# A change to a kernel

A Trainium2 kernel in Tile. Each change is traced through the code before it is run; then its result is given, and at the end why.

## The inputs

From the reference program:

~~~python
D_MODEL = 2048
BATCH = 1
SEQ = 256
DEPTH = 1
ATT_PATTERNS = ((128, 1), (512, 4), (2048, 16))
N_GROUPS_A = len(ATT_PATTERNS)
HEADS_PER_GROUP = 8
HEAD_DIM = 64
N_HEADS_A = N_GROUPS_A * HEADS_PER_GROUP
QKV_WIDTH_A = N_HEADS_A * HEAD_DIM
WIDTH_A = HEADS_PER_GROUP * HEAD_DIM
ATT_BLOCK = 128
N_REL_BUCKETS = 32
REL_MAX_DIST = 2048
NEG_INF = -1e30
CHUNK = 128
WIDTH_B = 768
N_GROUPS_B = 6
GROUP_B = WIDTH_B // N_GROUPS_B
WIDTH_C = 768
SSM_GROUP = 16
N_GROUPS_C = WIDTH_C // SSM_GROUP
SSM_STATE = 64
DT_MIN = 1e-3
DT_MAX = 1e-1
N_BRANCH = 3
D_FF = -(-8 * D_MODEL // (3 * 256)) * 256
ALPHA = (2 * DEPTH) ** 0.25
BETA = (8 * DEPTH) ** -0.25
IN_SPLIT = (QKV_WIDTH_A, QKV_WIDTH_A, QKV_WIDTH_A, 2 * WIDTH_B, WIDTH_C, N_BRANCH * D_MODEL)
IN_COLS = sum(IN_SPLIT)
kernel_name = 'hybrid_dilated_attn_gmlp_s5_deepnorm'
_first_inputs = setup_inputs
_narrow_inputs = setup_inputs
~~~

The reference program's inputs, by name, type and shape:

~~~text
x: float32 [1, 256, 2048]
w_in: float32 [1, 2048, 13056]
b_in: float32 [1, 13056]
rel_bias: float32 [32, 24]
sgu_ln_g: float32 [1, 768]
sgu_ln_b: float32 [1, 768]
w_s: float32 [1, 6, 128, 128]
b_s: float32 [1, 6, 128]
lam_re: float32 [1, 48, 64]
lam_im: float32 [1, 48, 64]
log_dt: float32 [1, 48]
b_re: float32 [1, 48, 64, 16]
b_im: float32 [1, 48, 64, 16]
c_re: float32 [1, 48, 16, 64]
c_im: float32 [1, 48, 16, 64]
d_skip: float32 [1, 768]
w_glu: float32 [1, 768, 768]
b_glu: float32 [1, 768]
w_pa: float32 [1, 512, 2048]
w_pb: float32 [1, 768, 2048]
w_pc: float32 [1, 768, 2048]
w_o: float32 [1, 2048, 2048]
ln1_g: float32 [1, 2048]
ln1_b: float32 [1, 2048]
w_ffn_in: float32 [1, 2048, 11264]
w_ffn_out: float32 [1, 5632, 2048]
ln2_g: float32 [1, 2048]
ln2_b: float32 [1, 2048]
~~~

## The kernel

This version passes the check below. Parts that the changes do not touch are left out, as marked.

~~~python
import math
from contextlib import ExitStack
import numpy as np
import concourse.bass as bass
import concourse.tile as tile
from concourse import mybir
from concourse._compat import with_exitstack
F32 = mybir.dt.float32
F32R = mybir.dt.float32r
I32 = mybir.dt.int32
AF = mybir.ActivationFunctionType
ALU = mybir.AluOpType
D = 2048
S = 256
H = 8
KD = D // 128
NF = 44
ALPHA = 2.0 ** 0.25
EPS = 1e-5
NEG = -1e30
L_TAB = 13 * 127
NJ = 24
C_UC, C_Q, C_K, C_G2, C_ZU, C_G01, C_GLU, C_DS = 0, 6, 18, 30, 46, 52, 84, 90
@with_exitstack
def hybrid_layer(ctx: ExitStack, tc: tile.TileContext, d: dict, out: bass.AP):
    nc = tc.nc
    const = ctx.enter_context(tc.tile_pool(name="const", bufs=1))
    sb = ctx.enter_context(tc.tile_pool(name="sb", bufs=1))
    psp = ctx.enter_context(tc.tile_pool(name="psp", bufs=1, space=bass.MemoryType.PSUM))
    dram = ctx.enter_context(tc.tile_pool(name="dram", bufs=1, space=bass.MemoryType.DRAM))
    V, A, G, T = nc.vector, nc.scalar, nc.gpsimd, nc.tensor
    RAW_BUFS, HL_BUFS, AHEAD = 4, 4, 3
    def bank(tag="mm"):
        return psp.tile([128, 512], F32, tag=tag, bufs=4, name=f"ps_{tag}")
    def tmp(n=512):
        if n <= 256:
            t = sb.tile([128, 256], F32, tag="t1", bufs=6, name="tmp1")
        else:
            t = sb.tile([128, 512], F32, tag="t2", bufs=6, name="tmp2")
        return t[:, :n]
    def s6(shape, dt, name):
        return sb.tile(shape, dt, tag="s6", bufs=11, name=name)
    def copy_split(hi, lo, src, scale=1.0):
        A.activation(hi, src, AF.Copy, scale=scale)
        if scale == 1.0:
            V.tensor_tensor(lo, src, hi.bitcast(F32), op=ALU.subtract)
        else:
            V.scalar_tensor_tensor(lo, src, scale, hi.bitcast(F32), op0=ALU.mult, op1=ALU.subtract)
    class Unit:
        def __init__(self, src, k, n, mm, post=None, before=None, uses=1, home=None, fence=False):
            self.src, self.k, self.n = src, k, n
            self.mm, self.post, self.before = mm, post, before
            self.uses, self.home, self.fence = uses, home, fence
    units = []
    marks = {}
    def wide_mm(ps, h, l, act, k0, js, total):
        for j in js:
            k = k0 + j
            a = act(k)
            last = k == total - 1
            T.matmul(ps, lhsT=h[:, j * 128:(j + 1) * 128], rhs=a, start=k == 0, stop=last)
            T.matmul(ps[:, 0:256], lhsT=l[:, j * 128:(j + 1) * 128], rhs=a[:, 0:256],
                     start=False, stop=last, skip_group_check=True)
    def wide(srcs, kk, act, post, before=None, st=None, only=None):
        st = {} if st is None else st
        total = kk * len(srcs)
        def mk(u):
            def mm(h, l):
                if u == 0:
                    st["ps"] = bank()
                wide_mm(st["ps"], h, l, act, u * kk, range(kk), total)
            return mm
        for u, src in enumerate(srcs):
            if only is None or u == only:
                last = u == len(srcs) - 1
                units.append(Unit(src, kk, 128, mk(u), (lambda: post(st["ps"])) if last else None,
                                  before if u == 0 else None))
    def quad(items, act, hook=None, homes=None):
        sts = [{} for _ in items]
        held = []
        for i, (srcs, post) in enumerate(items):
# ... lines 82 to 84 left out
            def mm(h, l, i=i):
                held.append((h, l))
                if i == 3:
                    for q in range(2):
                        for e in range(4):
                            hook(q, e)
                            if q == 0:
                                sts[e]["ps"] = bank()
                            wide_mm(sts[e]["ps"], *held[e], act, 0, range(4 * q, 4 * q + 4), 16)
                    hook(2, 0)
            units.append(Unit(srcs[0], 8, 128, mm, uses=0, home=homes[i], fence=True))
        for i, (srcs, post) in enumerate(items):
            wide(srcs, 8, act, post, st=sts[i], only=1)
    def tall_mm(ps, h, l, act, k0, kk, n, t, total):
        for j in range(kk):
            k = k0 + j
            a = act(k)
            hs, ls = h[:, j * n:(j + 1) * n], l[:, j * n:(j + 1) * n]
            ah, al = a[:, t * 128:(t + 1) * 128], a[:, 256 + t * 128:256 + (t + 1) * 128]
            T.matmul(ps[:, :n], lhsT=ah, rhs=hs, start=k == 0, stop=False)
            T.matmul(ps[:, :n], lhsT=ah, rhs=ls, start=False, stop=False)
            T.matmul(ps[:, :n], lhsT=al, rhs=hs, start=False, stop=k == total - 1)
    def tall(srcs, kk, n, act, post, before=None, late=None):
        st = {}
        total = kk * len(srcs)
        first_held = len(srcs) - HL_BUFS if late else len(srcs)
        held = []
        def mk(u):
            def mm(h, l):
                if u == 0:
                    st["ps"] = [bank(), bank()]
                if u < first_held:
                    for t in range(2):
                        tall_mm(st["ps"][t], h, l, act, u * kk, kk, n, t, total)
                    return
                held.append((h, l))
                if u == len(srcs) - 1:
                    for t in range(2):
                        for i, (hh, ll) in enumerate(held):
                            tall_mm(st["ps"][t], hh, ll, act, (first_held + i) * kk, kk, n, t, total)
                            late(t, i)
                        post(st["ps"], t)
            return mm
        for u, src in enumerate(srcs):
            last = u == len(srcs) - 1
            units.append(Unit(src, kk, n, mk(u), (lambda: post(st["ps"])) if last and not late else None,
                              before if u == 0 else None,
                              uses=1 if u < first_held else HL_BUFS if last else 0))
    tasks = []
    def spawn(gen, rate=1, first=False):
        tasks.append((gen, rate, first))
        return gen
    def step_tasks(first):
        for it in list(tasks):
            for _ in range(it[1] if it[2] == first else 0):
                try:
                    next(it[0])
                except StopIteration:
                    tasks.remove(it)
                    break
    deferred = []
    def later(fn):
        deferred.append([fn, 1])
    def run_deferred():
        for it in list(deferred):
            if it[1] == 0:
                deferred.remove(it)
                it[0]()
            else:
                it[1] -= 1
    def finish(g):
        for it in list(tasks):
            if it[0] is g:
                for _ in g:
                    pass
                tasks.remove(it)
    with tc.manual_schedule():
        xT = sb.tile([128, KD, 512], F32R, tag="t32", bufs=1, name="xT")
        raws, hl = {}, {}
        def raw_tile():
            return sb.tile([128, 1024], F32, tag="raw", bufs=RAW_BUFS, name="raw")
        def load(n):
            u = units[n]
            r = raw_tile()
            nc.sync.dma_start(r[:, :u.k * u.n], u.src)
            raws[n] = r
        def split_h(n):
            u = units[n]
            m = u.k * u.n
            if u.home:
                h, l = u.home()
            else:
                h = sb.tile([128, 1024], F32R, tag="wh", bufs=HL_BUFS, name="wh")
                l = sb.tile([128, 1024], F32R, tag="wl", bufs=HL_BUFS, name="wl")
            A.activation(h[:, :m], raws[n][:, :m], AF.Copy)
            hl[n] = (h, l)
        def split_l(n):
            m = units[n].k * units[n].n
            h, l = hl[n]
            V.tensor_tensor(l[:, :m], raws.pop(n)[:, :m], h[:, :m].bitcast(F32), op=ALU.subtract)
        pos = {}
        def advance(ahead):
            seq = pos["seq"]
            while True:
                m = pos["h"]
                if m < pos["load"] and seq[m][1] < pos["n"] + 1 + ahead and (
                        units[seq[m][0]].home or pos["live"] < HL_BUFS):
                    split_h(seq[m][0])
                    pos["h"] += 1
                    pos["live"] += 0 if units[seq[m][0]].home else 1
                elif not top_up():
                    break
        def top_up():
            seq = pos["seq"]
            if pos["load"] < len(seq) and pos["load"] - pos["l"] < RAW_BUFS:
                load(seq[pos["load"]][0])
                pos["load"] += 1
                return True
            return False
        def remainders():
            while pos["l"] < pos["h"]:
                split_l(pos["seq"][pos["l"]][0])
                pos["l"] += 1
                top_up()
        s5 = {}
        bcol = const.tile([128, 96], F32, name="bcol")
        ident = const.tile([128, 128], F32, name="ident")
        def actx(k):
            return xT[:, k, :]
        def wb(i):
            return [d["w_b"][i, :, u * 8:(u + 1) * 8, :].rearrange("p k c -> p (k c)") for u in range(2)]
        def add_bias(ps, col, dst, scale=1.0):
            t = tmp(256)
            A.activation(t, ps[:, 256:512], AF.Identity, bias=bcol[:, col:col + 1], scale=scale)
            if scale == 1.0:
                V.tensor_tensor(dst, ps[:, 0:256], t, op=ALU.add)
            else:
                V.scalar_tensor_tensor(dst, ps[:, 0:256], scale, t, op0=ALU.mult, op1=ALU.add)
        big = {}
        def post_uc(c):
            def post(ps):
                if c == 0:
                    big["uT"] = s6([128, 6, 256], F32, "uT")
                add_bias(ps, C_UC + c, big["uT"][:, c, :])
                if c == 5:
                    spawn(s5_block(0), 3)
                    spawn(tables())
            return post
        def post_qk(nm, c, col, scale):
            def post(ps):
                if c % 6 == 0:
                    big[nm, c // 6] = s6([128, 6, 256], F32, f"{nm}{c // 6}")
                add_bias(ps, col + c, big[nm, c // 6][:, c % 6, :], scale)
            return post
        def load_row(nm, g, n):
            def before():
                big["row"] = tmp(n)
                nc.sync.dma_start(big["row"], d[nm][g * n:(g + 1) * n].partition_broadcast(128))
            return before
        def post_v(g):
            def post(ps):
                bv = big["row"]
                for t in range(2):
                    if g == 0:
                        big["v", t] = s6([128, 1536], F32, f"v{t}")
                    V.tensor_tensor(big["v", t][:, g * 512:(g + 1) * 512], ps[t], bv, op=ALU.add)
                if g == 2:
                    marks["att"] = spawn(attention(), first=True)
            return post
        def before_z():
            big["z0"] = sb.tile([128, 16, 256], F32, tag="t16", bufs=1, name="z0")
        def post_zu(c):
            def post(ps):
                add_bias(ps, C_ZU + c, big["z0"][:, c, :])
            return post
        def z0v(t):
            return big["z0"][:, 6 + 3 * t:9 + 3 * t, :].rearrange("p a b -> p (a b)")
        def post_zv(g):
            def post(ps):
                for t in range(2):
                    A.activation(z0v(t)[:, g * 384:(g + 1) * 384], ps[t][:, :384], AF.Copy)
                if g == 1:
                    finish(marks["att"])
                    marks["gmlp"] = spawn(gmlp())
            return post
        def s5_setup():
            P = s5["P"]
            PI = sb.tile([128, NJ], I32, tag="s5i", bufs=1, name="s5i")
            keep = const.tile([128, 3, NJ, 2], F32, name="s5keep")
            bm = s6([128, 2, NJ, 32], F32, "bm")
            bb = s6([128, 2, NJ, 32], F32, "bb")
            tmpb = s6([128, 2, NJ, 32], F32, "bbt")
            nc.sync.dma_start(bm, d["b_s5"])
            s5["keep"] = keep
            free = list(range(39, 2, -1))
            lr, li, ldt = P[:, 0, :], P[:, 1, :], P[:, 2, :]
            def new():
                return P[:, free.pop(), :]
            pt = new()
            def ts(o, a, s1, s2, op0, op1=None):
                if op1 is None:
                    G.tensor_scalar(o, a, s1, None, op0=op0)
                else:
                    G.tensor_scalar(o, a, s1, s2, op0=op0, op1=op1)
            def tt(o, a, b, op):
                G.tensor_tensor(o, a, b, op=op)
            def stt(o, a, s, b, op0, op1):
                ts(pt, a, s, None, op0)
                tt(o, pt, b, op1)
            MAGIC = 12582912.0
# ... lines 295 to 325 left out
            for _ in range(4):
                yield
            s, c = new(), new()
            V.tensor_scalar(s, q, 1.0 / math.factorial(13), None, op0=ALU.mult)
            V.tensor_scalar(c, q, 1.0 / math.factorial(16), None, op0=ALU.mult)
            for n in (14, 12, 10, 8, 6, 4, 2):
                V.scalar_tensor_tensor(c, c, (-1.0) ** (n // 2) / math.factorial(n), q, op0=ALU.add, op1=ALU.mult)
                if n > 2:
                    V.scalar_tensor_tensor(s, s, (-1.0) ** ((n - 4) // 2) / math.factorial(n - 3),
                                           r if n == 4 else q, op0=ALU.add, op1=ALU.mult)
            yield
            cm, sn = new(), new()
            V.scalar_tensor_tensor(sn, c, 1.0, s, op0=ALU.add, op1=ALU.mult)
# ... lines 339 to 357 left out
            tt(ci, ci, n2, ALU.mult)
            s5["cm"] = s6([128, 2, NJ, 32], F32, "cm")
            nc.sync.dma_start(s5["cm"], d["c_s5"])
            for _ in range(3):
                yield
            bc = [128, NJ, 32]
            crb, cib = cr.unsqueeze(2).to_broadcast(bc), ci.unsqueeze(2).to_broadcast(bc)
            for e, (p, m, op) in ((G, (0, 1, ALU.subtract)), (V, (1, 0, ALU.add))):
                e.tensor_tensor(bb[:, p], bm[:, p], crb, op=ALU.mult)
                e.tensor_tensor(tmpb[:, p], bm[:, m], cib, op=ALU.mult)
                e.tensor_tensor(bb[:, p], bb[:, p], tmpb[:, p], op=op)
                yield
            yield
            bbT = s6([128, 6, 2, 128], F32, "bbT")
            for c3 in range(3):
                ps = bank("sd")
# ... lines 374 to 380 left out
        def s5_block(b):
            if b == 0:
                for g in [marks["s5"]]:
                    finish(g)
                cm = s5["cm"]
                A.activation(cm[:, 1].rearrange("p j h -> p (j h)"), cm[:, 1].rearrange("p j h -> p (j h)"),
                             AF.Copy, scale=-1.0)
            uT, bbT, keep = big["uT"], s5["bbT"], s5["keep"]
            X = sb.tile([128, NJ, 2, 128], F32, tag="x24", bufs=1, name="X")
            s5["X"] = X
            Xq = X.rearrange("p (c jj) r t -> p c jj r t", jj=4)
            for cp in range(3):
                for jj in range(4):
                    pq, p0 = bank("sd"), 32 * jj
                    for c2 in range(2):
                        for ri in range(2):
                            c = 2 * cp + c2
                            u = uT[p0:p0 + 32, c, :].rearrange("p (r i) -> p r i", r=4)
                            o = (c2 * 2 + ri) * 128
                            T.matmul(pq[:, o:o + 128], lhsT=bbT[p0:p0 + 32, c, ri, :],
                                     rhs=u[:, :, 32 * b:32 * b + 32],
                                     start=True, stop=True, tile_position=(p0, 0))
                    A.activation(Xq[:, 2 * cp:2 * cp + 2, jj], pq.rearrange("p (c r t) -> p c r t", c=2, r=2),
                                 AF.Copy)
                    if jj % 2:
                        yield
            t1 = sb.tile([128, NJ, 2], F32, tag="sc", bufs=2, name="t1")
            t2 = sb.tile([128, NJ, 2], F32, tag="sc", bufs=2, name="t2")
            st = keep[:, 2]
            def col(t):
                return (t % 4) * 32 + t // 4
            for t in range(128):
                if t == 0:
                    if b == 0:
                        continue
                    prev = st
                else:
                    prev = X[:, :, :, col(t - 1)]
                cur = X[:, :, :, col(t)]
                G.tensor_tensor(t1, keep[:, 0], prev, op=ALU.mult)
                G.tensor_tensor(t2, keep[:, 1], prev[:, :, ::-1], op=ALU.mult)
                G.tensor_tensor(cur, cur, t1, op=ALU.add)
                G.tensor_tensor(cur, cur, t2, op=ALU.add)
            if b == 0:
                G.tensor_copy(st, X[:, :, :, col(127)])
        def s5_out(b):
            uT, X, cm = big["uT"], s5["X"], s5["cm"]
            for c in range(6):
                ps = bank("sd")
                for jj in range(4):
                    j = 4 * c + jj
                    for ri in range(2):
                        T.matmul(ps[32 * jj:32 * jj + 32, 0:128], lhsT=cm[:, ri, j, :], rhs=X[:, j, ri, :],
                                 start=ri == 0, stop=ri == 1, tile_position=(0, 32 * jj))
                u = uT[:, c, :].rearrange("p (r i) -> p r i", r=4)[:, :, 32 * b:32 * b + 32]
                V.scalar_tensor_tensor(u, u, bcol[:, C_DS + c:C_DS + c + 1],
                                       ps[:, 0:128].rearrange("p (r i) -> p r i", r=4), op0=ALU.mult, op1=ALU.add)
                yield
            if b == 0:
                spawn(s5_block(1), 3)
            else:
                for c in range(6):
                    if c % 3 == 0:
                        big["yc", c // 3] = s6([128, 3, 512], F32R, f"yc{c // 3}")
                    y = big["yc", c // 3][:, c % 3, :]
                    A.activation(uT[:, c, :], uT[:, c, :], AF.Gelu_apprx_tanh)
                    copy_split(y[:, 0:256], y[:, 256:512], uT[:, c, :])
                    if c % 2:
                        yield
        def act_yc(k):
            return big["yc", k // 3][:, k % 3, :]
        def act_yc2(k):
            return big["yc2", k // 3][:, k % 3, :]
        def post_glu(c):
            def post(ps):
                if c % 3 == 0:
                    big["yc2", c // 3] = s6([128, 3, 512], F32R, f"yc2{c // 3}")
                s = tmp(256)
                add_bias(ps, C_GLU + c, s)
                A.activation(s, s, AF.Tanh, scale=0.5)
                def rest():
                    V.scalar_tensor_tensor(s, s, 1.0, big["uT"][:, c, :], op0=ALU.add, op1=ALU.mult)
                    y = big["yc2", c // 3][:, c % 3, :]
                    copy_split(y[:, 0:256], y[:, 256:512], s, 0.5)
                later(rest)
            return post
        def tables():
            rel = sb.tile([33, 24], F32, tag="rel", bufs=1, name="rel")
            nc.sync.dma_start(rel[0:32, :], d["rel"])
            V.memset(rel[32:33, :], 1.0)
            tb = s6([8, 12, 127], F32, "tb")
            tb2 = tmp(127)[0:8]
            oh = s6([33, 1524], F32, "oh")
            nc.sync.dma_start(oh, d["oh"][:, 0:1524])
            oh2 = tmp(127)[0:33]
            nc.sync.dma_start(oh2, d["oh"][:, 1524:1651])
            for _ in range(5):
                yield
            for blk in range(4):
                ps = bank("sd")
                n = 4 if blk < 3 else 1
                for i in range(n):
                    m = blk * 4 + i
                    g = 0 if m < 7 else 1 + (m - 7) % 2
                    src = oh[:, m * 127:(m + 1) * 127] if m < 12 else oh2
                    T.matmul(ps[0:8, i * 128:i * 128 + 127], lhsT=rel[:, g * 8:(g + 1) * 8], rhs=src,
                             start=True, stop=True)
                if blk < 3:
                    V.tensor_copy(tb[:, blk * 4:blk * 4 + n, :],
                                  ps[0:8].rearrange("p (a b) -> p a b", b=128)[:, :, 0:127])
                else:
                    V.tensor_copy(tb2, ps[0:8, 0:127])
            s1 = dram.tile([8, L_TAB], F32, name="tab1")
            s2 = dram.tile([8, 64, L_TAB], F32, name="tab2")
            nc.sync.dma_start(s1[:, 0:1524], tb.rearrange("p a b -> p (a b)"))
            nc.sync.dma_start(s1[:, 1524:1651], tb2)
            for _ in range(4):
                yield
            for h2 in range(4):
                nc.sync.dma_start(s2[2 * h2:2 * h2 + 2],
                                  s1[2 * h2:2 * h2 + 2].unsqueeze(1).to_broadcast([2, 64, L_TAB]))
                yield
            big["tab"] = s2
        def load_bias(h, t):
            bt = tmp()
            a = big["tab"][h]
            for rr in range(2):
                rq = 2 * t + rr
                for half, blk in ((0, 3 - rq), (1, 7 + 2 * (1 - rr))):
                    src = bass.AP(tensor=a.tensor, offset=a.offset + blk * 127 + 63,
                                  ap=[[L_TAB - 1, 64], [127, 4], [1, 64]])
                    nc.sync.dma_start(bt[rr * 64:(rr + 1) * 64, half * 256:half * 256 + 256]
                                      .rearrange("p (a b) -> p a b", a=4), src)
            return bt
        def attention():
            order = [(hp, e) for hp in range(4) for e in range(2)]
            big["ya"] = [s6([128, 2, 512], F32R, f"ya{i}") for i in range(2)]
            nxt = [load_bias(0, t) for t in range(2)]
            yield
            pT = [[big["z0"][:, 12 + 2 * t:14 + 2 * t, :].rearrange("p a b -> p (a b)") for t in range(2)], None]
            def values(hp):
                ya = bank("sd")
                for t in range(2):
                    for c in range(4):
                        g = max(0, c - 1)
# ... lines 526 to 531 left out
                y = big["ya"][hp // 2][:, hp % 2, :]
                copy_split(y[:, 0:256], y[:, 256:512], ya[:, 0:256])
            for n, (hp, e) in enumerate(order):
                if n and e == 0:
# ... lines 536 to 542 left out
                for t in range(2):
                    for g in range(3):
# ... lines 545 to 549 left out
                        else:
                            o = lg[t][:, 256:512].rearrange("p (a g i) -> p a g i", a=2, g=2)[:, :, g - 1, :]
                            T.matmul(o, lhsT=qa, rhs=ka[:, t * 128:(t + 1) * 128], start=True, stop=True)
                yield
                pn = [tmp(256), tmp(256)]
                sm = [sb.tile([128, 4], F32, tag="sm", bufs=4, name="sm") for _ in range(2)]
                for t in range(2):
                    V.tensor_tensor_reduce(p[t], lg[t], p[t], -1.0, 3.0e38, ALU.add, ALU.min, sm[t][:, 0:1])
                    A.activation(p[t], p[t], AF.Exp, bias=sm[t][:, 0:1], scale=-1.0, accum_out=sm[t][:, 1:2])
                for t in range(2):
                    V.reciprocal(sm[t][:, 2:3], sm[t][:, 1:2])
# ... lines 561 to 563 left out
                    V.tensor_scalar(p[t][:, 0:256], p[t][:, 0:256], sm[t][:, 2:3], None, op0=ALU.mult)
                yield
                pt = [bank("sd"), bank("sd")]
                for t in range(2):
# ... lines 568 to 570 left out
                if e == 1:
                    pT[1] = [tmp(), tmp()]
                for t in range(2):
                    A.activation(pT[e][t], pt[t], AF.Copy)
                yield
            values(3)
        def gmlp():
            row = [tmp(384) for _ in range(2)]
            big["gm"] = s6([128, 2, 768], F32, "gm")
            mask = tmp()
            wms = []
            for g in range(2):
# ... lines 583 to 586 left out
            def load_w(g):
                wms.append(tmp())
                nc.sync.dma_start(wms[g], d["ws"][g])
            for g in range(3):
                load_w(g)
            yield
            big["zu"] = s6([128, 6, 256], F32, "zu")
            zv = big["zv"] = s6([128, 2, 768], F32, "zv")
            for t in range(2):
                for g in range(2):
                    z = z0v(t)[:, g * 384:(g + 1) * 384]
                    V.tensor_tensor(z, z, row[g], op=ALU.add)
                yield
            for t in range(2):
                A.activation(zv[:, t, :], z0v(t), AF.Gelu_apprx_tanh)
            st = sb.tile([128, 2, 2, 6], F32, tag="sm2", bufs=1, name="st")
            mv = sb.tile([128, 2, 2], F32, tag="sm3", bufs=1, name="mv")
            rs = sb.tile([128, 2], F32, tag="sm4", bufs=1, name="rs")
            for i in range(2):
                A.activation(big["zu"][:, 3 * i:3 * i + 3, :], big["z0"][:, 3 * i:3 * i + 3, :], AF.Gelu_apprx_tanh)
            yield
            for t in range(2):
                for g in range(2):
                    V.bn_stats(st[:, t, g, :], zv[:, t, g * 384:(g + 1) * 384])
                V.bn_aggr(mv[:, t, :], st[:, t].rearrange("p a b -> p (a b)"))
                yield
            rstd(mv[:, :, 1], rs, 2)
            yield
            for t in range(2):
                V.tensor_scalar(zv[:, t, :], zv[:, t, :], mv[:, t, 0:1], rs[:, t:t + 1],
                                op0=ALU.subtract, op1=ALU.mult)
                yield
            gm = big["gm"]
            for t in range(2):
                V.tensor_tensor(zv[:, t, :], zv[:, t, :], gm[:, 0, :], op=ALU.mult)
                yield
                V.tensor_tensor(zv[:, t, :], zv[:, t, :], gm[:, 1, :], op=ALU.add)
                yield
            bs = s6([128, 6, 256], F32, "bs")
            nc.sync.dma_start(bs, d["b_s"].rearrange("g t -> (g t)").partition_broadcast(128))
            for g in range(3, 5):
                load_w(g)
            def mask_w(g):
                V.tensor_tensor(wms[g], wms[g], mask, op=ALU.mult)
            for g in range(2):
                mask_w(g)
                yield
            for g in range(6):
                wm = wms[g]
# ... lines 636 to 638 left out
                for s in range(2):
                    T.matmul(ps[:, 0:256], lhsT=zv[:, s, g * 128:(g + 1) * 128], rhs=wm[:, s * 256:(s + 1) * 256],
                             start=s == 0, stop=s == 1)
                yield
                if g % 3 == 0:
                    big["yb", g // 3] = s6([128, 3, 512], F32R, f"yb{g // 3}")
                V.tensor_tensor(bs[:, g, :], ps[:, 0:256], bs[:, g, :], op=ALU.add)
                V.tensor_tensor(bs[:, g, :], bs[:, g, :], big["zu"][:, g, :], op=ALU.mult)
                if g < 4:
                    mask_w(g + 2)
                yield
                y = big["yb", g // 3][:, g % 3, :]
                copy_split(y[:, 0:256], y[:, 256:512], bs[:, g, :])
        eps = const.tile([128, 2], F32, name="eps")
        for i in range(2):
            G.memset(eps[:, i:i + 1], (EPS, 4 * EPS)[i])
        def rstd(var, out, n, i=0):
            w = sb.tile([128, 4, 2], F32, tag="nw", bufs=2, name="nw")
            v, r, t, y = (w[:, i, :n] for i in range(4))
            A.activation(r, var, AF.Sqrt, bias=eps[:, i:i + 1])
            V.tensor_scalar(v, var, (EPS, 4 * EPS)[i], None, op0=ALU.add)
            V.reciprocal(y, r)
            V.tensor_tensor(t, y, y, op=ALU.mult)
            V.tensor_tensor(t, t, v, op=ALU.mult)
            V.tensor_scalar(t, t, -0.5, 1.5, op0=ALU.mult, op1=ALU.add)
            V.tensor_tensor(out, y, t, op=ALU.mult)
        def gate(f, b):
            if b < 2:
                return big["gx"][:, f % 6, :]
            return big["g2", f // 6][:, f % 6, :]
        def post_gate(f, b):
            def post(ps):
                if (f, b) == (0, 0):
                    big["gx"] = s6([128, 6, 256], F32, "gx")
                if b == 2 and f % 6 == 0:
                    big["g2", f // 6] = s6([128, 6, 256], F32, f"g2{f // 6}")
                s = gate(f, b)
                add_bias(ps, (C_G2 + f) if b == 2 else C_G01 + 2 * f + b, s)
                later(lambda: A.activation(s, s, AF.Tanh, scale=0.5))
            return post
        def act_p(k):
            if k < 4:
                return big["ya"][k // 2][:, k % 2, :]
            if k < 10:
                return big["yb", (k - 4) // 3][:, (k - 4) % 3, :]
            return act_yc2(k - 10)
        def p_unit(f, b, before=None):
            k0, k1 = ((0, 4), (4, 10), (10, 16))[b]
            st = {}
            def mm(h, l):
                st["ps"] = o = bank()[:, 0:256]
                for j in range(k1 - k0):
                    a = act_p(k0 + j)
                    hs, ls = h[:, j * 128:(j + 1) * 128], l[:, j * 128:(j + 1) * 128]
                    T.matmul(o, lhsT=hs, rhs=a[:, 0:256], start=j == 0, stop=False)
                    T.matmul(o, lhsT=hs, rhs=a[:, 256:512], start=False, stop=False)
                    T.matmul(o, lhsT=ls, rhs=a[:, 0:256], start=False, stop=j == k1 - k0 - 1)
            def post():
                if (f, b) == (0, 0):
                    big["mab"] = sb.tile([128, 16, 256], F32, tag="t16", bufs=1, name="mab")
                if b == 2 and f % 3 == 0:
                    big["m", f // 3] = s6([128, 3, 512], F32R, f"m{f // 3}")
                g, m = gate(f, b), big["mab"][:, f, :]
                V.scalar_tensor_tensor(g if b else m, g, 1.0, st["ps"], op0=ALU.add, op1=ALU.mult)
                if b:
                    (G if b == 2 else V).tensor_tensor(m, m, g, op=ALU.add)
                if b == 2:
                    y = big["m", f // 3][:, f % 3, :]
                    later(lambda: copy_split(y[:, 0:256], y[:, 256:512], m))
            units.append(Unit(d["w_p"][f, :, k0:k1, :].rearrange("p k c -> p (k c)"), k1 - k0, 128, mm, post, before))
        def act_m(k):
            return big["m", k // 3][:, k % 3, :]
        def residual(g, ps, t, x, z, scale):
            V.scalar_tensor_tensor(z, x, scale, ps, op0=ALU.mult, op1=ALU.add)
            V.bn_stats(big["st"][:, t, g, :], z)
        def zcols(t, g):
            return big["z"][:, t, g * 512:(g + 1) * 512]
        def load_res(g):
            def before():
                if g == 0:
                    big["z"] = sb.tile([128, 2, D], F32, tag="t16", bufs=1, name="z")
                    big["st"] = sb.tile([128, 2, 4, 6], F32, tag="lnst", bufs=1, name="lnst")
                if g == 1:
                    ln1_load()
                big["x"] = [tmp(), tmp()]
                for t in range(2):
                    nc.sync.dma_start(big["x"][t], d["x_tok"][t * 128:(t + 1) * 128, g * 512:(g + 1) * 512])
            return before
        def post_o(g):
            def post(ps, t=None):
                for e in range(2) if t is None else [t]:
                    residual(g, ps[e], e, big["x"][e], zcols(e, g), 2 * ALPHA)
                if t is not None:
                    norm_stats(t, 1)
                    ln1_norm(V, t, 0)
                    for c in range(1, 3):
                        ln1_norm(G, t, c)
            return post
        def late_o(t, i):
            pass
        def norm_stats(t, i=0):
            mv = sb.tile([128, 4], F32, tag="sm", bufs=4, name="mv")
            V.bn_aggr(mv[:, 0:2], big["st"][:, t].rearrange("p a b -> p (a b)"))
            rstd(mv[:, 1:2], mv[:, 2:3], 1, i)
            V.scalar_tensor_tensor(mv[:, 3:4], mv[:, 0:1], -1.0, mv[:, 2:3], op0=ALU.mult, op1=ALU.mult)
            big["mv", t] = mv
        def norm(eng, t, c, wg, wb_):
            z, mv = zcols(t, c), big["mv", t]
            if eng is V:
                u = tmp()
                V.scalar_tensor_tensor(u, z, mv[:, 0:1], wg, op0=ALU.subtract, op1=ALU.mult)
                V.scalar_tensor_tensor(z, u, mv[:, 2:3], wb_, op0=ALU.mult, op1=ALU.add)
            else:
                A.activation(z, z, AF.Identity, scale=mv[:, 2:3], bias=mv[:, 3:4])
                G.tensor_tensor(z, z, wg, op=ALU.mult)
                G.tensor_tensor(z, z, wb_, op=ALU.add)
        def ln1_load():
            big["ln1"] = [s6([128, 3, 512], F32, "ln1") for _ in range(3)]
            for i, nm in enumerate(("ln1_g", "ln1_b")):
                for c in range(4):
                    nc.sync.dma_start(ln1_w(i, c), d[nm][c * 512:(c + 1) * 512].partition_broadcast(128))
        def ln1_w(i, c):
            m = i * 4 + c
            return big["ln1"][m // 3][:, m % 3, :]
        def ln1_norm(eng, t, c):
            norm(eng, t, c, ln1_w(0, c), ln1_w(1, c))
        def ln1_turn(t, c):
            if "x1T" not in big:
                big["x1T"] = sb.tile([128, KD, 512], F32R, tag="t32", bufs=1, name="x1T")
            ps = bank("sd")
            for k in range(4):
                T.transpose(ps[:, k * 128:(k + 1) * 128], zcols(t, c)[:, k * 128:(k + 1) * 128], ident)
            big["turn", t, c] = ps
        def ln1_split(t, c):
            y = big["x1T"][:, c * 4:c * 4 + 4, :]
            copy_split(y[:, :, t * 128:(t + 1) * 128], y[:, :, 256 + t * 128:256 + (t + 1) * 128],
                       big["turn", t, c].rearrange("p (k t) -> p k t", k=4))
        def ln1_hook(q, e):
            todo = {(0, 0): [(0, 0), (1, 0)], (0, 1): [(0, 1)], (0, 2): [(0, 2)], (0, 3): [(1, 1)],
                    (1, 0): [(0, 3)], (1, 1): [(1, 2)], (1, 2): [(1, 3)]}
            for t, c in todo.get((q, e), ()):
                ln1_turn(t, c)
                ln1_split(t, c)
            if q == 0 and e in (1, 2):
                ln1_norm(V, e - 1, 3)
            if (q, e) == (0, 3):
                advance(5)
                remainders()
        def home_x24(i):
            def home():
                if i == 0:
                    big["pre"] = sb.tile([128, 3, 2, 1024], F32R, tag="x24", bufs=1, name="pre")
                return big["pre"][:, i, 0, :], big["pre"][:, i, 1, :]
            return home
        def home_s6():
            return s6([128, 1024], F32R, "preh"), s6([128, 1024], F32R, "prel")
        def act_x1(k):
            return big["x1T"][:, k, :]
        def h_tile(f):
            if f < 12:
                if f == 0:
                    big["h0"] = sb.tile([128, 12, 512], F32R, tag="x24", bufs=1, name="h0")
                return big["h0"][:, f, :]
            i = (f - 12) // 3
            if (f - 12) % 3 == 0 and ("h", i) not in big:
                big["h", i] = s6([128, 3, 512], F32R, f"h{i}")
            return big["h", i][:, (f - 12) % 3, :]
        def act_h(k):
            return big["h0"][:, k, :] if k < 12 else big["h", (k - 12) // 3][:, (k - 12) % 3, :]
        def sum_halves(ps):
            s = tmp(256)
            A.activation(s, ps[:, 256:512], AF.Copy)
            V.tensor_tensor(s, ps[:, 0:256], s, op=ALU.add)
            return s
        def post_f1(f, up):
            def post(ps):
                s = sum_halves(ps)
                if not up:
                    w = tmp(256)
                    A.activation(w, s, AF.Tanh, scale=0.5)
                    V.scalar_tensor_tensor(w, w, 1.0, s, op0=ALU.add, op1=ALU.mult)
                    big["silu"] = w
                else:
                    w = big["silu"]
                    V.tensor_tensor(w, w, s, op=ALU.mult)
                    y = h_tile(f)
                    copy_split(y[:, 0:256], y[:, 256:512], w, 0.5)
            return post
        def post_f2(g):
            def post(ps, t=None):
                if (g, t) == (0, None):
                    big["st"] = sb.tile([128, 2, 4, 6], F32, tag="lnst", bufs=1, name="lnst")
                for e in range(2) if t is None else [t]:
                    residual(g, ps[e], e, zcols(e, g), zcols(e, g), ALPHA)
                if t is not None:
                    norm_stats(t)
                    for c in range(4):
                        ln2_norm(G if t == 0 and c else V, t, c)
            return post
        def ln2_load():
            w = sb.tile([128, 2, D], F32, tag="t32", bufs=1, name="ln2w")
            for i, nm in enumerate(("ln2_g", "ln2_b")):
                nc.sync.dma_start(w[:, i, :], d[nm].partition_broadcast(128))
            big["ln2"] = w
        def ln2_norm(eng, t, c):
            w, sl = big["ln2"], slice(c * 512, (c + 1) * 512)
            norm(eng, t, c, w[:, 0, sl], w[:, 1, sl])
            orows = out.rearrange("(i r) c -> r i c", r=4)
            nc.sync.dma_start(orows[2 * t:2 * t + 2, :, sl], zcols(t, c))
        quad([(wb(c), post_uc(c)) for c in range(4)], actx)
        for c in range(4, 6):
            wide(wb(c), 8, actx, post_uc(c))
        for c in range(12):
            wide(wb(6 + c), 8, actx, post_qk("q", c, C_Q, 0.125))
        for c in range(12):
            wide(wb(18 + c), 8, actx, post_qk("k", c, C_K, 1.0))
        for g in range(3):
            tall([d["w_v"][g, i].rearrange("p k c -> p (k c)") for i in range(8)], 2, 512, actx, post_v(g),
                 before=load_row("b_v", g, 512))
        for c in range(6):
            wide(wb(46 + c), 8, actx, post_zu(c), before=before_z if c == 0 else None)
        for g in range(2):
            tall([d["w_zv"][g, i].rearrange("p k c -> p (k c)") for i in range(8)], 2, 384, actx, post_zv(g))
        def gates(f, b):
            wide(wb(30 + f if b == 2 else 52 + 2 * f + b), 8, actx, post_gate(f, b))
        def glu(c):
            wide([d["w_glu"][c].rearrange("p k c -> p (k c)")], 6, act_yc, post_glu(c),
                 before=(lambda: finish(marks["y1"])) if c == 0 else None)
        marks["a"] = len(units)
        gates(0, 0)
        for b in range(2):
            for f in range(16):
                if f < 15:
                    gates(f + 1, b)
                else:
                    gates(0, b + 1)
                p_unit(f, b, (lambda: finish(marks["gmlp"])) if (f, b) == (0, 1) else None)
        for f in range(1, 14):
            gates(f, 2)
        marks["glu"] = len(units)
        for c in range(6):
            glu(c)
        for f in range(14, 16):
            gates(f, 2)
        for f in range(16):
            p_unit(f, 2)
        for g in range(4):
            if g == 3:
                marks["o3"] = len(units)
            tall([d["w_o"][g, i].rearrange("p k c -> p (k c)") for i in range(8)], 2, 512, act_m, post_o(g),
                 before=load_res(g), late=late_o if g == 3 else None)
        f1 = []
        marks["f1"] = len(units)
        for f in range(NF):
            for up in range(2):
                f1.append(([d["w_f1"][2 * f + up, :, u * 8:(u + 1) * 8, :].rearrange("p k c -> p (k c)")
                            for u in range(2)], post_f1(f, up)))
        quad(f1[:4], act_x1, hook=ln1_hook, homes=[home_x24(i) for i in range(3)] + [home_s6])
        for srcs, post in f1[4:]:
            wide(srcs, 8, act_x1, post)
        for g in range(4):
            tall([d["w_f2"][g, i].rearrange("p k c -> p (k c)") for i in range(22)], 2, 512, act_h, post_f2(g),
                 before=ln2_load if g == 0 else None, late=(lambda t, i: None) if g == 3 else None)
        Y0, Y1 = marks["a"], marks["glu"] - 8
        def load_x(i):
            r = raw_tile()
            nc.sync.dma_start(r, d["xT"][:, i * 4:(i + 1) * 4, :].rearrange("p k t -> p (k t)"))
            return r
        def split_x(i, r):
            rv = r.rearrange("p (k t) -> p k t", k=4)
            y = xT[:, i * 4:(i + 1) * 4, :]
            copy_split(y[:, :, 0:256], y[:, :, 256:512], rv)
        s5["P"] = sb.tile([128, 40, NJ], F32, tag="x24", bufs=1, name="s5p")
        nc.gpsimd.dma_start(s5["P"][:, 0:3, :], d["s5p"])
        nc.gpsimd.dma_start(bcol, d["bcol"])
        nc.gpsimd.dma_start(ident, d["ident"])
        r0 = load_x(0)
        load(0)
        r1 = load_x(1)
        r2 = load_x(2)
        split_x(0, r0)
        split_h(0)
        split_l(0)
        split_x(1, r1)
        load(1)
        r3 = load_x(3)
        G.tensor_scalar(bcol[:, C_Q:C_Q + 12], bcol[:, C_Q:C_Q + 12], 0.125, None, op0=ALU.mult)
        split_x(2, r2)
        split_h(1)
        split_l(1)
        split_x(3, r3)
        seq = [(m, m) for m in range(len(units))]
        first = marks["f1"]
        early = [(first + i, marks["o3"]) for i in range(4)]
        pos.update(load=2, h=2, l=2, live=2, seq=seq[:marks["o3"]] + early + seq[marks["o3"]:first] + seq[first + 4:])
        marks["s5"] = spawn(s5_setup())
        for n, u in enumerate(units):
            pos["n"] = n
            if not u.fence:
                advance(AHEAD)
            if n not in hl or n in raws or u.uses != 1:
                remainders()
            if u.before:
                u.before()
            u.mm(*hl.pop(n))
            pos["live"] -= u.uses
            if n == Y0:
                spawn(s5_out(0), 3)
            if n == Y1:
                marks["y1"] = spawn(s5_out(1), 2)
            step_tasks(True)
            if u.post:
                u.post()
            run_deferred()
            step_tasks(False)
            if not u.fence:
                remainders()
_OUT = (S, D)
def _bucket(dist):
    max_exact = 16
    dd = np.maximum(dist, 1).astype(np.float32)
    scale = (32 - max_exact) / math.log(2048 / max_exact)
    large = max_exact + (np.log(dd / max_exact) * scale).astype(np.int32)
    large = np.minimum(large, 31)
    return np.where(dist < max_exact, dist, large).astype(np.int32)
def _one_hot():
    oh = np.zeros((33, 13, 127), np.float32)
    y = np.arange(127)
    for m in range(13):
        g, dl = (0, m - 3) if m < 7 else (1 + (m - 7) % 2, (m - 7) // 2 - 1)
        dil = (1, 4, 16)[g]
        dist = -4 * (y - 63) - dl
        ok = (dist >= 0) & (dist % dil == 0) & (dist <= 128 * dil)
        b = _bucket(np.maximum(dist, 0))
        oh[b[ok], m, y[ok]] = 1.0
        oh[32, m, ~ok] = NEG
    return oh.reshape(33, 13 * 127)
def _perm(a, axis):
    a = np.moveaxis(a, axis, 0)
    a = a.reshape((64, 4) + a.shape[1:]).swapaxes(0, 1).reshape(a.shape)
    return np.moveaxis(a, 0, axis)
def _lay_out(inp):
    g = {n: np.asarray(a) for n, a in inp.items()}
    o = {}
    x = _perm(g["x"][0], 0)
    o["x_tok"] = x
    o["xT"] = x.T.reshape(KD, 128, S).transpose(1, 0, 2)
    w, b = g["w_in"][0], g["b_in"][0]
    def ftiles(a):
        k, n = a.shape
        return a.reshape(k // 128, 128, n // 128, 128).transpose(2, 1, 0, 3)
    def ktiles(a, n, kk):
        k, m = a.shape
        return a.reshape(k // (128 * kk), kk, 128, m // n, n).transpose(3, 0, 2, 1, 4)
    q, k, v, zu, zv, uc = (slice(0, 1536), slice(1536, 3072), slice(3072, 4608), slice(4608, 5376),
                           slice(5376, 6144), slice(6144, 6912))
    gl = [slice(6912 + i * D, 6912 + (i + 1) * D) for i in range(3)]
    g01 = np.stack([ftiles(w[:, gl[0]]), ftiles(w[:, gl[1]])], 1).reshape(32, 128, KD, 128)
    o["w_b"] = np.concatenate([ftiles(w[:, s]) for s in (uc, q, k, gl[2], zu)] + [g01])
    b01 = np.stack([b[gl[0]].reshape(16, 128), b[gl[1]].reshape(16, 128)], 1).reshape(32, 128)
    o["bcol"] = np.concatenate([b[s].reshape(-1, 128) for s in (uc, q, k, gl[2], zu)] + [b01] +
                               [g["b_glu"][0].reshape(6, 128), g["d_skip"][0].reshape(6, 128)]).T
    o["w_v"] = ktiles(w[:, v], 512, 2)
    o["w_zv"] = ktiles(w[:, zv], 384, 2)
    o["b_v"], o["b_zv"] = b[v], b[zv]
    o["w_glu"] = ftiles(g["w_glu"][0])
    o["w_p"] = np.concatenate([ftiles(g[n][0]) for n in ("w_pa", "w_pb", "w_pc")], axis=2)
    o["w_o"] = ktiles(g["w_o"][0], 512, 2)
    f1 = g["w_ffn_in"][0]
    ff = f1.shape[1] // 2
# ... lines 1009 to 1023 left out
    def states(a):
        return a.reshape(NJ, 2, 64).transpose(1, 2, 0).reshape(128, NJ)
    ldt = np.broadcast_to(g["log_dt"][0][:, None], (48, 64))
    o["s5p"] = np.stack([states(g["lam_re"][0]), states(g["lam_im"][0]), states(ldt)], 1)
    def block_diagonal(a):
        r = np.zeros((2, 64, NJ, 2, 16), np.float32)
        a = a.reshape(NJ, 2, 64, 16)
        for e in range(2):
            r[e, :, :, e, :] = a[:, e].transpose(1, 0, 2)
        return r.reshape(128, NJ, 32)
# ... lines 1034 to 1039 left out
def kernel(**inputs):
# ... lines 1041 to 1044 left out
    for n, a in _lay_out(inputs).items():
        arrays[f"in_{n}_dram"] = a
        d[n] = nc.dram_tensor(f"in_{n}_dram", a.shape, mybir.dt.from_np(a.dtype), kind="ExternalInput").ap()
    out = nc.dram_tensor("out_0_dram", _OUT, F32, kind="ExternalOutput").ap()
# ... lines 1049 to 1053 left out
~~~

## The check

Each version is built for the chip and then run in the instruction-level simulator with its race detector on. The run must end, and the outputs must be finite and agree with the reference within bounds. A version can fail by a data race, a semaphore race, a deadlock, NaN or inf, wrong values, a read of memory that it has not written, or a refusal by the build. The simulator fills memory that was never written with NaN and refuses most reads of bytes that still belong to an earlier tile. Tile gives a tile its slot at its first write; tiles of one tag take their slots in the order in which the code first writes them, while other ready work may be reordered; a deadlock over slots is found when the kernel is built.

## Change 1, to the kernel above

~~~diff
--- before.py
+++ after.py
@@ -143,8 +143,8 @@
                     tasks.remove(it)
                     break
     deferred = []
-    def later(fn):
-        deferred.append([fn, 1])
+    def later(fn, wait=1):
+        deferred.append([fn, wait])
     def run_deferred():
         for it in list(deferred):
             if it[1] == 0:
@@ -443,10 +443,12 @@
                     if c % 3 == 0:
                         big["yc", c // 3] = s6([128, 3, 512], F32R, f"yc{c // 3}")
                     y = big["yc", c // 3][:, c % 3, :]
-                    A.activation(uT[:, c, :], uT[:, c, :], AF.Gelu_apprx_tanh)
+                    if c == 0:
+                        for i in range(2):
+                            A.activation(uT[:, 3 * i:3 * i + 3, :], uT[:, 3 * i:3 * i + 3, :], AF.Gelu_apprx_tanh)
+                        yield
                     copy_split(y[:, 0:256], y[:, 256:512], uT[:, c, :])
-                    if c % 2:
-                        yield
+                    yield
         def act_yc(k):
             return big["yc", k // 3][:, k % 3, :]
         def act_yc2(k):
@@ -455,14 +457,18 @@
             def post(ps):
                 if c % 3 == 0:
                     big["yc2", c // 3] = s6([128, 3, 512], F32R, f"yc2{c // 3}")
-                s = tmp(256)
+                if c == 0:
+                    big["gs"] = s6([128, 6, 256], F32, "gs")
+                s = big["gs"][:, c, :]
                 add_bias(ps, C_GLU + c, s)
-                A.activation(s, s, AF.Tanh, scale=0.5)
+                y = big["yc2", c // 3][:, c % 3, :]
                 def rest():
                     V.scalar_tensor_tensor(s, s, 1.0, big["uT"][:, c, :], op0=ALU.add, op1=ALU.mult)
-                    y = big["yc2", c // 3][:, c % 3, :]
-                    copy_split(y[:, 0:256], y[:, 256:512], s, 0.5)
-                later(rest)
+                    later(lambda: copy_split(y[:, 0:256], y[:, 256:512], s, 0.5), 0)
+                def tanh():
+                    A.activation(s, s, AF.Tanh, scale=0.5)
+                    later(rest, 0)
+                later(tanh)
             return post
         def tables():
             rel = sb.tile([33, 24], F32, tag="rel", bufs=1, name="rel")
@@ -899,7 +905,7 @@
         for g in range(4):
             tall([d["w_f2"][g, i].rearrange("p k c -> p (k c)") for i in range(22)], 2, 512, act_h, post_f2(g),
                  before=ln2_load if g == 0 else None, late=(lambda t, i: None) if g == 3 else None)
-        Y0, Y1 = marks["a"], marks["glu"] - 8
+        Y0, Y1 = marks["a"], marks["glu"] - 15
         def load_x(i):
             r = raw_tile()
             nc.sync.dma_start(r, d["xT"][:, i * 4:(i + 1) * 4, :].rearrange("p k t -> p (k t)"))
@@ -945,7 +951,7 @@
             if n == Y0:
                 spawn(s5_out(0), 3)
             if n == Y1:
-                marks["y1"] = spawn(s5_out(1), 2)
+                marks["y1"] = spawn(s5_out(1))
             step_tasks(True)
             if u.post:
                 u.post()
~~~

### Trace

1. The diff, hunk by hunk.
 - `later(fn, wait=1)`: the deferred entry's counter becomes a parameter.
 - `s5_out(1)`: six in-place Gelus on `uT[:, c, :]` become two over three blocks each, with a yield after them and one after each `copy_split`.
 - `post_glu`: `s` moves from a `t1` tile to a slice of a new `s6` tile `gs` [128,6,256]; tanh, multiply and split become a chain of three deferred calls.
 - `Y1`: `marks["glu"] - 8` becomes `- 15`.
 - `spawn(s5_out(1), 2)` loses its rate 2.

2. Does the deferred chain run in order? `run_deferred` walks `list(deferred)`, a snapshot. For glu unit n, `post` appends `[tanh, 1]`; the same unit's `run_deferred` takes it to 0. At n+1 `tanh` runs and appends `[rest, 0]`, which is not in that snapshot. At n+2 `rest` runs and appends the split with 0. At n+3 the split runs. Each piece runs once, in the order tanh, multiply, split. `deferred.remove(it)` compares entries by their function first, and the closures are distinct objects, so the right entry leaves.

3. Do the closures hold the right names? `s`, `y`, `tanh` and `rest` are locals of one call of `post`, and `c` is the argument of `post_glu`. `y` is now taken in `post` itself, after `big["yc2", c // 3]` is set when `c % 3 == 0`. For c=4, `y` is block 1 of `yc2` number 1, set at c=3. Nothing is bound late to a loop variable.

4. Is `yc2` complete before `p_unit(0, 2)` reads it? With G = `marks["glu"]`, each glu is one unit (a single source), so c=5 is unit G+5 and its split is emitted in unit G+8. `gates(14, 2)` and `gates(15, 2)` take two units each, G+6 to G+9. The first `p_unit(f, 2)` is G+10, whose `mm` calls `act_yc2(k - 10)`. The last write is emitted two units before the first read, so Tile has a writer to make the matmul wait on. The margin is positive, unlike what a delay of four more units would give.

5. When does `s5_out(1)` run? `for f in range(1, 14): gates(f, 2)` gives 26 units, indices 0 to 25 ahead of G. Y1 is index 11, the second unit of f=6; before it was index 18. The task is spawned after `u.mm` with `first=False`, so `step_tasks(False)` of the same unit takes the first step.
 There are six yields in the matmul loop, one after the Gelus and six after the splits: 13. At rate 1, yields land in units Y1 to Y1+12 = G-3, and the generator ends at G-2. The last `copy_split`, c=5, is emitted in unit G-3. `glu(0)` begins at G and its `before` calls `finish(marks["y1"])`; the task is already gone, so that loop finds nothing. `marks["y1"]` is set by then. `act_yc` therefore reads only written blocks.

6. Does the earlier Y1 overtake the state recurrence? `s5_out(0)` is spawned at Y0 with rate 3, so its six yields take two units, and it then spawns `s5_block(1)` at rate 3. That generator yields at jj = 1 and 3 for three values of cp, six times, and then emits the whole recurrence in one step. All this falls within a handful of units after `marks["a"]`. Between there and Y1 lie the whole `for b in range(2): for f in range(16)` loop and f=1 to 6 of the third gate. `s5["X"]` is block 1's tile, and the matmuls in `s5_out(1)` have its writers recorded. TensorE may stall longer on GpSimd, but the recurrence's inputs (`keep`, X) need no later TensorE work, so no cycle of waits arises.

7. The merged Gelu: is uT final before it? For each c, `V.scalar_tensor_tensor(u, u, ...)` updates columns `32 * b:32 * b + 32` of each r; the Gelus are emitted after all six, on the seventh step. Both operands are the same [128,3,256] slice of SBUF, 768 elements, exactly in place; i=0 covers blocks 0–2 and i=1 covers 3–5. They run only under `c == 0`, so no block gets Gelu twice. Splits for c=0 to 5 read afterwards, with `yc` 0 allocated at c=0 and `yc` 1 at c=3.

8. Can the `s6` tag (11 slots) hold one more tile? A slot is not fixed by rotation, since uT outlives far more than eleven later `s6` tiles. Count live tiles in the span:
 - Y1 to G-4: uT, cm, `g2` 0 (from `gates(0, 2)`), `g2` 1 (from f=6), then `yc` 0 and `yc` 1: 6. ya, yb, gx, gm, zv, zu, bs and bbT have had their last readers emitted (`p_unit(15, 1)`, `s5_block(1)`, `gmlp`).
 - G-3: `g2` 2 at f=12: 7.
 - Glu: gs, `yc2` 0, `yc2` 1: 10 even if cm is still counted.
 - `p_unit(f, 2)`: uT, both `yc` and gs end by G+8. Left are three `g2`, two `yc2`, then `m` 0 to `m` 5: 11 at most, fewer since `g2` 0 ends after f=5.
 - From `marks["o3"]`: six `m`, three ln1, preh and prel: 11, with gs long gone.
 The limit is met without a tile waiting on work emitted after it.

9. Is gs read before written? `add_bias(ps, C_GLU + c, s)` writes slice c through VectorE from one PSUM input and the SBUF `t`; the tanh, multiply and split read only slice c. Its 6 KiB per partition equals the largest of the other `s6` tiles (6 × 256 × 4), so the slot size does not grow. `s` is F32 and the split writes F32R tiles as before. The Trainium skill's PSUM page allows at most one PSUM tensor input for a VectorE instruction, and `ps[:, 0:256]` is the only one there.

10. Do neighbours that share a resource suffer? `t1` loses a user (the long-lived `s`); `add_bias` still takes one short-lived `tmp(256)`. The gate tanh for f=14 mixes with the glu chain in `deferred`, but touches `g2` only. The "sd" banks in `s5_out(1)` are each read by the VectorE op emitted straight after their matmuls, and spreading them out lowers pressure.

11. Weighing: the riskiest new access is the delayed split of `yc2` block 5 against `p_unit(0, 2)`; it closes because `for f in range(14, 16): gates(f, 2)` puts four units between. The extra `s6` tile stays within eleven, and `s5_out(1)` ends before `glu(0)`. The left-out lines of `attention` and `s5_setup` concern earlier phases. No fault was met, and a pass is forecast.

Verdict before the run: it passes the check (chance of passing: 93 in 100).

### Result

The version passed the check.

## Why change 1 passed

A near version read memory that it had not written, or went out of bounds:

~~~text
RuntimeError: Attempt to read data for sbuf tensor yc21_7719 (id: 947) accessed memory that's potentially conflicting with
  - yb1_5036 (line 42, id: 580)
~~~

From that version to this one:

~~~diff
--- before.py
+++ after.py
@@ -144,6 +144,6 @@
                     break
     deferred = []
-    def later(fn):
-        deferred.append([fn, 1])
+    def later(fn, wait=1):
+        deferred.append([fn, wait])
     def run_deferred():
         for it in list(deferred):
@@ -465,8 +465,8 @@
                 def rest():
                     V.scalar_tensor_tensor(s, s, 1.0, big["uT"][:, c, :], op0=ALU.add, op1=ALU.mult)
-                    later(lambda: copy_split(y[:, 0:256], y[:, 256:512], s, 0.5))
+                    later(lambda: copy_split(y[:, 0:256], y[:, 256:512], s, 0.5), 0)
                 def tanh():
                     A.activation(s, s, AF.Tanh, scale=0.5)
-                    later(rest)
+                    later(rest, 0)
                 later(tanh)
             return post
~~~

The delayed chain in `post_glu` could most easily have broken it: `p_unit(0, 2)` reads `yc2` in its `u.mm`, so the deferred split for c=5 must be emitted before that unit.

With G = `marks["glu"]`, c=5 is unit G+5. `for f in range(14, 16): gates(f, 2)` fills G+6 to G+9, so `p_unit(0, 2)` is G+10. Here `later(tanh)` runs the tanh at G+6. `later(rest, 0)` puts `rest` at G+7, and the split's `0` puts it at G+8, two units before the read.

The near version kept a counter of 1 on every stage, so each cost two rounds after the tanh: tanh G+6, `rest` G+8, split G+10. In G+10, `u.mm` precedes `run_deferred()`, so the matmul read block 2 of the second `yc2` tile before its writer had been emitted. The message fits: the read of `yc21_7719` met bytes of `yb1_5036`. The block index is likely, since the message names only the tile; c=4's split came at G+9, in time.

The rule comes from the code's emission order and the message: a reader emitted before its writer has nothing to wait for, and the bytes it reads still belong to the earlier tile.

The trace in hindsight. The forecast was right. Step 4 decided it, on step 2's count of the deferred rounds: split at G+8, first read at G+10. The recount agrees. Step 4 spoke of a delay of four more units; the near version shows that two more already fail. The pass settles for the simulator the doubt about the extra `gs` tile among 11 `s6` slots: the build found no deadlock. A chip run of this version is not run. Steps on `attention` and `s5_setup` left their hidden lines aside.

To carry over. When a change splits a deferred callback into a chain, count the unit in which the last stage is emitted for the last item, including whether `run_deferred` comes after that unit's `u.mm`, and compare it with the first reader's unit.
